# A change to a kernel

A Trainium2 kernel in raw Bass. Each change is traced through the code before it is run; then its result is given, and at the end why.

## The inputs

From the reference program:

~~~python
D_MODEL = 2048
BATCH = 1
SEQ = 256
DEPTH = 2
HEAD_DIM = 128
A_HEADS = 6
A_HALF = HEAD_DIM // 2
A_WIDTH = A_HEADS * HEAD_DIM
B_HEADS = 6
B_WIDTH = B_HEADS * HEAD_DIM
B_Q_RANK = 512
B_KV_RANK = 256
IDX_HEADS = 16
IDX_DIM = 64
TOPK_MAX = 256
C_GROUPS = 4
C_GROUP_DIM = 128
C_WIDTH = C_GROUPS * C_GROUP_DIM
CHUNK = 128
MIX_WIDTH = A_WIDTH + B_WIDTH + C_WIDTH
IN_SIZES = (A_WIDTH, A_WIDTH, A_WIDTH, B_Q_RANK, B_KV_RANK, IDX_DIM, IDX_HEADS, C_WIDTH, C_WIDTH)
IN_COLS = sum(IN_SIZES)
MEM_LEN = 256
X_HEADS = 4
X_DIM = 128
FFN_HIDDEN = ((-(-8 * D_MODEL // 3) + 255) // 256) * 256
REL_BUCKETS = 32
REL_MAX_DIST = 128
REL_HEADS = A_HEADS + B_HEADS
Q_BLOCK = 128
EPS = 1e-6
DEPTH_2 = 1
HEAD_DIM_2 = 64
N_Q_HEADS = D_MODEL // 128
N_KV_HEADS = 4
Q_PER_KV = N_Q_HEADS // N_KV_HEADS
ATTN_W = N_Q_HEADS * HEAD_DIM_2
KV_W = N_KV_HEADS * HEAD_DIM_2
WINDOW = 128
BLOCK = 128
SSM_W = D_MODEL // 2
GROUP = 16
N_GROUPS = SSM_W // GROUP
STATE = 64
NORM_EPS = 1e-6
def setup_inputs(seed=0):
    out = dict(first_inputs(seed))
    for name, value in second_inputs(seed + 1).items():
        if name != "x":
            out[name + "_2"] = value
    return out
def setup_inputs(seed=0):
    import zlib
    import numpy as np
    out = dict(_drawn_inputs(seed))
    spreads = {}
    factors = {'c_ln_g': 2.932,
     'c_ln_b': 6.368,
     'norm_w_2': 8.0,
     'q_norm_w_2': 8.0,
     'k_norm_w_2': 8.0,
     'sinks_2': 8.0,
     'A_re_2': 64.0,
     'A_im_2': 64.0,
     'log_dt_2': 64.0,
     'B_re_2': 64.0,
     'B_im_2': 64.0,
     'C_re_2': 64.0,
     'C_im_2': 64.0,
     'b_glu_2': 53.093}
    for name, (base, spread) in spreads.items():
        noise = np.random.default_rng([zlib.crc32(name.encode()), seed]).standard_normal(out[name].shape)
        drawn = base * np.exp(spread * noise) if base else spread * noise
        out[name] = __import__('jax').numpy.asarray(drawn.astype(out[name].dtype))
    for name, factor in factors.items():
        out[name] = (out[name] * factor).astype(out[name].dtype)
    return out
~~~

## The kernel

This version passes the check below. Parts that the changes do not touch are left out, as marked.

~~~python
import math
from contextlib import ExitStack
import concourse.bass as bass
import numpy as np
from concourse import mybir
F32 = mybir.dt.float32
F32R = mybir.dt.float32r
ALU = mybir.AluOpType
ACT = mybir.ActivationFunctionType
AX = mybir.AxisListType
P = 128
D = 2048
KD = D // P
T = 256
NT = T // P
L = 2
HA, HB, HX = 6, 6, 4
NIDX = 16
TOPK = 64
FF = 5632
# ... lines 21 to 25 left out
SLOTS = 4
# ... lines 27 to 31 left out
        self.units = kchunks // KU
        self.parity, self.turn = index % 2, index // 2
        self.end = unit + self.units
# ... lines 35 to 42 left out
NJ = FF // W
START = [(f"mem_{a}{l}", KD, W, form) for l in range(L) for a, form in (("k", "C"), ("v", "T"))]
MG, MU = plan(START)
LAYER = [("cq", KD, W, "T"), ("ckv", KD, 336, "T"), ("qk0", KD, W, "C"), ("qi0", 4, W, "C"), ("qi1", 4, W, "C"),
# ... lines 47 to 49 left out
MIXING = [name for name, *_ in LAYER]
# ... lines 51 to 57 left out
LG, LU = plan(LAYER)
# ... lines 59 to 82 left out
    units = [("unit", g, n) for g in groups for n in range(g.units)]
# ... lines 84 to 90 left out
def mixing_steps():
    ends, at = {}, 0
# ... lines 93 to 95 left out
    steps = [(ends[name] + (name not in ("ckv", "cu")), "out", name) for name in MIXING]
    steps += [(ends["cq"] + 2, "rs"), (ends["cq"] + 4, "rsb")]
    steps += [(ends["ckv"], "latents"), (ends["ckv"] + 3, "bq"), (ends["ckv"] + 3, "bkv")]
    at = ends["qi1"] + 2
# ... lines 100 to 102 left out
    for tag, at, pitch, late in (("b", ends["uv1"] + 2, 3, (1, 2, 3, 4)), ("a", ends["va1"] - 3, 2, (1, 2, 3, 4))):
# ... lines 104 to 112 left out
    if step in ("aL", "aT", "aV", "bL", "bT", "bV"):
        return [f"{step}{at[0]}"]
    if step in ("wL", "wT", "wV"):
# ... lines 116 to 132 left out
NCT = 8
def second_steps():
    steps = [(1, "head_rows"), (5, "head_turns")]
    for k in range(8):
        at = 6 + 2 * k
# ... lines 138 to 140 left out
    at, ends = 0, {}
    for name in names:
        at += SG[name].units
# ... lines 144 to 158 stand in the diff
SMIX = second_steps()
STURNS = [f"norm{q}" for q in range(4)] + [name for step in SMIX for name in turns_of(*step)]
STP = numbered(STURNS + ([] if len(STURNS) % 2 == 0 else ["end"]))
HIS = {n: i for i, n in enumerate(["bq", "bkv", "xV0", "xV1"] + [f"h{j}" for j in range(NJ)])}
COUNTS = {"unit": (LU, 48, MU), "acc": (LN // 2, 6, len(START) // 2), "turn": (NTP, 2, len(MTP)),
# ... lines 164 to 169 left out
class Pos:
    def __init__(self, layer, turn=None):
        self.layer, self.turn = layer, turn
    def n(self, kind, count):
        per, step, before = COUNTS[kind] if isinstance(kind, str) else (kind, 0, 0)
        if self.layer is None:
            return count
        value = self.layer * per + (before + count)
        return value if self.turn is None or not step else self.turn * step + value
# ... lines 179 to 193 left out
    _at += _n
NSC = _at
# ... lines 196 to 202 stand in the diff
        base = place[0]
        ctx.enter_context(nc.sbuf_tensor("arena", [P, (nc.sbuf_usable_end - base) // 4 - 16], F32))
        def at_offset(name, offset, shape, dt=F32):
            return nc.alloc_sbuf_tensor_at(name, shape, dt, offset=offset)
        def sb(name, shape, dt=F32):
            here = place[0]
# ... lines 209 to 227 left out
        bias = sb("bias", [P, HA + HB, T])
        ident = sb("ident", [P, P])
        mhalf = sb("mhalf", [P, 40])
        small = sb("small", [P, 384])
        spar = sb("spar", [P, NSC])
        ssm = sb("ssm", [P, 6, 32])
# ... lines 234 to 238 left out
        iota = sb("iota", [P, T])
# ... lines 240 to 244 left out
        r_at = place[0]
# ... lines 246 to 263 left out
        junk = at_offset("junk", r_at, [P, D])
        qxT = at_offset("qxT", r_at + 8192, [P, HX, T])
        sg = at_offset("sg", r_at, [P, NT, W])
# ... lines 267 to 272 stand in the diff
        oneh = at_offset("oneh", bias_at + 6144, [32, TOEP])
        relt = at_offset("relt", bias_at + 7680, [32, 12])
        memT = at_offset("memT", qp_at, [P, KD, T])
# ... lines 276 to 290 stand in the diff
        kT = at_offset("kT", r_at + 12288, [P, 4, T])
        vpad = at_offset("vpad", r_at + 16384, [P, NT, 4, 2, P])
# ... lines 293 to 300 stand in the diff
        zg = [at_offset(f"zg{n}", y_at + 4096 * n, [P, 4, T]) for n in range(2)]
# ... lines 302 to 307 left out
        sr = [at_offset(f"sr{n}", r_at + 4096 * n, [P, 4, T]) for n in range(2)]
        st = at_offset("st", r_at + 8192, [P, 4, T])
        bpad = [at_offset(f"bpad{n}", r_at + 12288 + 4096 * n, [P, 2, 4, P]) for n in range(2)]
# ... lines 311 to 316 left out
        def sem(name):
            return ctx.enter_context(nc.semaphore(name))
        raw_loaded = [sem(f"raw_loaded{s}") for s in range(SLOTS)]
# ... lines 320 to 394 left out
        ag_split = sem("ag_split")
# ... lines 396 to 403 stand in the diff
        ys_split = sem("ys_split")
# ... lines 405 to 426 left out
        one_, round_ = small[:, 248:249], small[:, 249:250]
        rsx = small[:, 250:252]
        lamp = small[:, 256:384].rearrange("p (a n) -> p a n", n=64)
        def flat(tensor):
            names = " ".join("abcd"[:len(tensor.shape) - 1])
            return tensor[tuple(slice(None) for _ in tensor.shape)].rearrange(f"p {names} -> p ({names})")
        def pcol(name, n=0):
            return par[:, PC[name].start + n:PC[name].start + n + 1]
        def take_turn(pe, pos, turn):
            pe.wait_ge(tp_read[turn % 2], pos.n("turn2", turn // 2 + 1))
            return tp[turn % 2]
        def see_turn(eng, pos, turn):
            eng.wait_ge(tp_full, pos.n("turn", turn + 1))
            return tp[turn % 2]
        def after_turn(eng, pos, turn):
            eng.wait_ge(tp_read[turn % 2], pos.n("turn2", turn // 2 + 2))
        def see_group(eng, pos, g):
            eng.wait_ge(unit_used, pos.n("unit", g.end + SLOTS))
            return (accC if g.form == "C" else acc)[g.parity]
        def after_group(eng, pos, g):
            eng.wait_ge(acc_read[g.parity], pos.n("acc", g.turn + 2))
# ... lines 448 to 452 left out
        ROUND = 1.5 * 2.0 ** 23
        PI_IN = 3.1415925
        HALF_IN = 0.49999997
# ... lines 456 to 492 left out
        def _(pe):
# ... lines 494 to 605 left out
            for layer in range(L):
# ... lines 607 to 742 left out
                def across(pos, j):
                    pe.wait_ge(gated, pos.n("gated", j + 1))
                    transposes(pos, LTP[f"h{j}"], [(c, t, hm[j % 2][:, t, c * P:(c + 1) * P])
                                                   for c in range(4) for t in range(NT)])
                def down(pos, j):
                    after_turn(pe, pos, LTP[f"h{j}"])
                    for n in range(4):
                        product(pos, LG[f"down{j}_{n}"], hTh, hTl)
                product(pos, LG["gate0"], xh, xl, unit_ready=ready)
                product(pos, LG["up0"], xh, xl)
                with pe.Fori(0, (NJ - 1) // 2) as turn:
                    here = Pos(layer, turn)
# ... lines 755 to 766 left out
            for step, *at in SMIX:
# ... lines 768 to 811 left out
                elif step == "inputs":
                    c = at[0]
                    pe.wait_ge(bc_loaded[c % 2], 16 * (c // 2 + 1))
                    if c == 0:
                        after_group(pe, pos, SG["u1"])
                    for m, part in enumerate(("re", "im")):
                        o = take_turn(pe, pos, STP[f"s{c}_{part}"])
                        for j in range(4):
                            last = nc.tensor.matmul(o[:, j, :], bpad[c % 2][:, m, j, :], uT[:, c, :],
                                                    start=True, stop=True)
                        last.then_inc(tp_full, 1)
# ... lines 823 to 828 stand in the diff
                            last = nc.tensor.matmul(o[:, 0, :], cpad[m][:, j * P:(j + 1) * P], sd[m][:, j, :],
# ... lines 830 to 842 left out
        class Splitter:
            LEAD = SLOTS - 1
            def __init__(self, split):
                self.split, self.next = split, 0
            def ahead(self, pos, g, limit=LU + SLOTS):
                while self.next < min(g.end + self.LEAD, limit):
                    self.split(pos, self.next)
                    self.next += 1
            def before(self, pos, g, n, limit):
                while self.next < min(g.unit + n + 1 + self.LEAD, limit):
                    self.split(pos, self.next)
                    self.next += 1
# ... lines 855 to 857 left out
        def _(act):
            def split(pos, u):
                s = u % SLOTS
                act.wait_ge(raw_loaded[s], pos.n("raw", 16 * (u // SLOTS + 1)))
                act.wait_ge(unit_used, pos.n("unit", u + 1))
                nc.scalar.activation(hi[s][:, :, :], raw[s][:, :, :], ACT.Copy).then_inc(hi_done, 1)
# ... lines 864 to 987 left out
            for layer in range(L):
# ... lines 989 to 994 left out
                for step, *at in MIX:
# ... lines 996 to 1041 left out
                    elif step == "ix":
# ... lines 1043 to 1048 left out
                        nc.scalar.activation(lg[n % 2][:, :, 0:P * (i + 1)], o[:, :, 0:P * (i + 1)], ACT.Relu,
                                             scale=float(64 ** -0.5)).then_inc(tp_read[LTP[f"ix{i}_{b}"] % 2], 1)
# ... lines 1051 to 1080 left out
                    elif step == "mix":
# ... lines 1082 to 1085 left out
                        else:
                            act.wait_ge(unit_used, pos.n("unit", LG["cu"].unit + 2 * n + 2 + SLOTS))
# ... lines 1088 to 1092 left out
                for i in range(NT):
                    act.wait_ge(max_ready, pos.n(14, 12 + i + 1))
                    o = see_turn(act, pos, LTP[f"xL{i}"])
                    for hd in range(HX):
                        last = nc.scalar.activation(xe[i][:, hd, :], o[:, hd, :], ACT.Exp, scale=rsx[:, i:i + 1],
                                                    bias=nmx[i][:, hd:hd + 1], accum_out=sm[i][:, hd:hd + 1])
                    last.then_inc(tp_read[LTP[f"xL{i}"] % 2], 1)
                for i in range(NT):
                    o = see_turn(act, pos, LTP[f"xT{i}"])
                    nc.scalar.activation(xz[i][:, :, :], o[:, :, :], ACT.Copy).then_inc(tp_read[LTP[f"xT{i}"] % 2], 1)
                    o = see_turn(act, pos, LTP[f"xV{i}"])
                    nc.scalar.activation(cqh[:, :, i * P:(i + 1) * P], o[:, :, 0:P], ACT.Copy).then_inc(x_hi, 1)
                squares_out(pos, 1, [LG[f"xo{n}"] for n in range(4)])
                raw_norm(pos, 2, "fpre", LTP, lambda c: pcol("f_pre_g", c), LG["gate0"])
                def gate(pos, j):
                    g = LG[f"gate{j}"]
                    units.ahead(pos, g)
                    a = see_group(act, pos, g)
                    if j:
                        act.wait_ge(gated, pos.n("gated", j))
                    else:
                        act.wait_ge(in_roots, pos.n("norm", 3 * NT))
                    for t in range(NT):
                        last = nc.scalar.activation(sg[:, t, :], a[:, t, :], ACT.Silu, scale=rs[:, t:t + 1])
                    last.then_inc(acc_read[g.parity], 1)
                def across(pos, j):
                    o = see_turn(act, pos, LTP[f"h{j}"])
# ... lines 1120 to 1133 stand in the diff
            pos = Pos(L)
            def ahead(name):
                units.ahead(pos, SG[name], SU)
            def read_out(name, out, func=ACT.Copy):
                g = SG[name]
                ahead(name)
                a = see_group(act, pos, g)
                nc.scalar.activation(out, a[:, :, :], func).then_inc(acc_read[g.parity], 1)
# ... lines 1142 to 1147 stand in the diff
            def w_exps(k):
                S = P * (k // 4 + 1)
                act.wait_ge(max_ready, pos.n(14, k + 1))
                for r in range(4):
# ... lines 1152 to 1157 stand in the diff
                elif step == "out":
                    name = at[0]
# ... lines 1160 to 1185 left out
                elif step == "head_turns":
                    for n in range(2):
                        o = see_turn(act, pos, STP[f"tq{n}"])
                        for m in range(2):
                            rows_ = slice(64 * m, 64 * m + 64)
                            last = nc.scalar.activation(QP[rows_, 4 * n:4 * n + 4, m, :], o[rows_, :, :], ACT.Copy,
                                                        scale=q_w[rows_, :])
                        last.then_inc(tp_read[STP[f"tq{n}"] % 2], 1)
                    o = see_turn(act, pos, STP["tk"])
                    nc.scalar.activation(kT[:, :, :], o[:, :, :], ACT.Copy, scale=k_w)\
                      .then_inc(tp_read[STP["tk"] % 2], 1)
                elif step == "wE":
                    w_exps(at[0])
                elif step == "wT":
# ... lines 1200 to 1202 left out
                    nc.scalar.activation(zg[k % 2][:, :, 0:S], o[:, :, 0:S], ACT.Copy)\
                      .then_inc(tp_read[STP[f"wT{k}"] % 2], 1)
                elif step == "wV":
                    k = at[0]
                    i, g = k // 4, k % 4
# ... lines 1208 to 1242 stand in the diff
                    act.wait_ge(skipped, NCT)
                    nc.scalar.activation(uT[:, half, :], uT[:, half, :], ACT.Gelu_apprx_tanh)
                    act.drain()
                    nc.scalar.activation(ysh[:, half, :], uT[:, half, :], ACT.Copy).then_inc(ys_hi, 1)
            b_glu = SC["b_glu"].start
            for n in range(2):
# ... lines 1249 to 1259 left out
                nc.scalar.activation(prh[:, 4 * n:4 * n + 4, :], sg2[:, :, :], ACT.Copy).then_inc(glu_hi, 1)
# ... lines 1261 to 1270 left out
        def _(dve):
            def split(pos, u):
                s = u % SLOTS
                dve.wait_ge(hi_done, pos.n("unit", u + 1))
                nc.vector.tensor_tensor(lo[s][:, :, :], raw[s][:, :, :], hi[s][:, :, :].bitcast(F32),
                                        ALU.subtract).then_inc(split_done, 1)
# ... lines 1277 to 1296 left out
            def branch_out(pos, k, groups, add=False):
                for n, g in enumerate(groups):
# ... lines 1299 to 1305 left out
                    part = y[:, :, n * W:(n + 1) * W]
# ... lines 1307 to 1448 left out
            for layer in range(L):
# ... lines 1450 to 1664 left out
                def across(pos, j):
                    dve.wait_ge(x_hi, pos.n("hi", HIS[f"h{j}"] + 1))
                    o = tp[LTP[f"h{j}"] % 2]
                    nc.vector.tensor_tensor(hTl[:, :, :], o[:, :, :], hTh[:, :, :].bitcast(F32), ALU.subtract)\
                      .then_inc(tp_read[LTP[f"h{j}"] % 2], 1)
                def gate(pos, j):
                    g = LG[f"up{j}"]
                    units.ahead(pos, g)
                    if j == 0:
                        nc.vector.memset(y[:, :, :], 0.0)
                        dve.wait_ge(in_roots, pos.n("norm", 3 * NT))
                    after_group(dve, pos, LG[f"gate{j}"])
                    a = see_group(dve, pos, g)
                    for t in range(NT):
                        last = nc.vector.scalar_tensor_tensor(hm[j % 2][:, t, :], a[:, t, :], rs[:, t:t + 1],
                                                              sg[:, t, :], ALU.mult, ALU.mult)
                    last.then_inc(acc_read[g.parity], 1)
                    dve.drain().then_inc(gated, 1)
                def down(pos, j):
                    for n in range(4):
                        g = LG[f"down{j}_{n}"]
                        units.ahead(pos, g)
                        a = see_group(dve, pos, g)
# ... lines 1688 to 1701 stand in the diff
            pos = Pos(L)
            def ahead(name):
                units.ahead(pos, SG[name], SU)
            dve.wait_ge(par2_loaded, 16)
            for q in range(4):
                add_quad(q, True)
# ... lines 1708 to 1715 stand in the diff
            sq = y[:, 0, :]
            nc.vector.tensor_tensor(sq, flat(qt), flat(qt), ALU.mult)
# ... lines 1718 to 1741 left out
            def w_max(k):
# ... lines 1743 to 1746 left out
                nc.vector.scalar_tensor_tensor(zg[k % 2][:, :, 0:S], o[:, :, 0:S], SCALE_A,
                                               window[:, T - S:T].unsqueeze(1).to_broadcast([P, 4, S]),
                                               ALU.mult, ALU.add).then_inc(tp_read[STP[f"wL{k}"] % 2], 1)
# ... lines 1750 to 1755 left out
                nc.vector.tensor_tensor(snk[k % 2], sinks_, mx[k % 2], ALU.subtract).then_inc(max_ready, 1)
            for step, *at in SMIX:
# ... lines 1758 to 1777 left out
                elif step == "out":
                    name = at[0]
                    n = int(name[-1])
                    if name in ("ag0", "ag1"):
# ... lines 1782 to 1785 left out
                        part = attnT[:, 4 * n:4 * n + 4, :]
                        nc.vector.tensor_tensor(part, part, sg2[:, :, :], ALU.mult).then_inc(ag_mul, 1)
# ... lines 1788 to 1791 left out
                    elif name in ("ap0", "ap1", "ap2", "ap3"):
                        g = SG[name]
                        after_group(dve, pos, SG[f"ga{n}"])
# ... lines 1795 to 1841 stand in the diff
                    for j, s in enumerate(range(4 * c, 4 * c + 4)):
                        for m in range(2):
                            nc.vector.tensor_tensor_scan(sr[m][:, j, :], ssm[:, 0, s:s + 1].to_broadcast([P, T]),
                                                         sd[m][:, j, :], 0.0, ALU.mult, ALU.add)
# ... lines 1846 to 1856 stand in the diff
                    nc.vector.tensor_tensor(sd[0][:, :, :], sd[0][:, :, :], st[:, :, :], ALU.subtract)
                    nc.vector.tensor_tensor(sd[1][:, :, :], sd[1][:, :, :], sr[1][:, :, :], ALU.add).then_inc(states, 1)
                elif step == "ys":
                    n = at[0]
                    half = slice(4 * n, 4 * n + 4)
# ... lines 1862 to 1864 left out
                elif step == "skip":
# ... lines 1866 to 1868 left out
                    nc.vector.scalar_tensor_tensor(uT[:, c, :], uT[:, c, :], spar[:, col:col + 1], o[:, 0, :],
                                                   ALU.mult, ALU.add).then_inc(tp_read[STP[f"s{c}_y"] % 2], 1)
                    dve.drain().then_inc(skipped, 1)
            for n in range(2):
# ... lines 1873 to 1889 left out
                nc.vector.tensor_tensor(prl[:, 4 * n:4 * n + 4, :], sg2[:, :, :], prh[:, 4 * n:4 * n + 4, :].bitcast(F32),
                                        ALU.subtract).then_inc(glu_split, 1)
            def merged_low(n):
                dve.wait_ge(mix_hi, pos.n(4, n + 1))
                nc.vector.tensor_tensor(xl[:, 4 * n:4 * n + 4, :], mixT[:, 4 * n:4 * n + 4, :],
                                        xh[:, 4 * n:4 * n + 4, :].bitcast(F32), ALU.subtract).then_inc(mix_split, 1)
            for n in range(4):
# ... lines 1897 to 1903 left out
                gate = gsv[:, 4 * n:4 * n + 4, :]
                nc.vector.tensor_tensor(gate, gate, a[:, :, :], ALU.mult).then_inc(acc_read[g.parity], 1)
                dve.drain()
                part = mixT[:, 4 * n:4 * n + 4, :]
                nc.vector.tensor_tensor(part, part, gate, ALU.add).then_inc(merged_done, 1)
            merged_low(3)
            for n in range(4):
# ... lines 1911 to 1913 left out
                part = h[:, :, n * W:(n + 1) * W]
                nc.vector.tensor_tensor(part, part, a[:, :, :], ALU.add).then_inc(acc_read[g.parity], 1)
        @block.gpsimd
        def _(pool):
# ... lines 1918 to 2010 left out
            pool.dma_start(sink[:, :], sinks.to_broadcast([P, NQ])).then_inc(sink_loaded, 16)
            nc.gpsimd.memset(window[:, :], 0.0)
            pool.drain()
            nc.gpsimd.affine_select(out=window[:, 0:P], in_=window[:, 0:P], compare_op=ALU.is_gt, fill=NEG, base=0,
# ... lines 2015 to 2020 stand in the diff
            roots(qrs, qss, 1.0 / 64, 40, q_roots)
def bucket_rows():
    n = np.maximum(T - 1 - np.arange(TOEP), 0)
# ... lines 2024 to 2069 left out
    return np.concatenate([cols[n] for n in PC], axis=1)
# ... lines 2071 to 2073 left out
    return np.concatenate([parts[n] for n in BR])
def second_blocks(a):
    w_in, at, blocks = a["w_in_2"], 0, {}
# ... lines 2077 to 2087 left out
def second_params(a):
    state = lambda v: np.asarray(v).reshape(32, P).T
    cols = {"norm_w": columns(a["norm_w_2"]), "mem_g": columns(a["mem_g"]), "q_w": np.tile(a["q_norm_w_2"], 2)[:, None],
            "k_w": np.tile(a["k_norm_w_2"], 2)[:, None], "b_glu": columns(a["b_glu_2"]),
            "skip": columns(a["D_skip_2"]), "A_re": state(a["A_re_2"]), "A_im": state(a["A_im_2"]),
            "log_dt": state(np.repeat(a["log_dt_2"], 64))}
    return np.concatenate([cols[n] for n in SC], axis=1)
def input_maps(a):
    out = np.zeros((NCT, P, 2, 4, P), np.float32)
    for m, b in enumerate((a["B_re_2"], a["B_im_2"])):
        for g in range(64):
            c, q = g // 8, g % 8
# ... lines 2100 to 2111 stand in the diff
    a = {n: np.asarray(v) for n, v in inputs.items()}
    stream = [units_of(a["x_wkv"][l][:, n].reshape(D, W), MG[f"mem_{'kv'[n]}{l}"]) for l in range(L) for n in range(2)]
    for l in range(L):
# ... lines 2115 to 2129 left out
        "b_pad": input_maps(a),
        "c_pack": output_maps(a),
    }
    arrays = {f"in_{n}": np.ascontiguousarray(v) for n, v in arrays.items()}
    nc = bacc.Bacc("TRN2", target_bir_lowering=False, num_devices=1)
    ins = [nc.dram_tensor(n, v.shape, F32, kind="ExternalInput").ap() for n, v in arrays.items()]
# ... lines 2136 to 2141 stand in the diff
~~~

## The check

Each version is built for the chip and then run in the instruction-level simulator with its race detector on. The run must end, and the outputs must be finite and agree with the reference within bounds. A version can fail by a data race, a semaphore race, a deadlock, NaN or inf, wrong values, a read of memory that it has not written, or a refusal by the build. The simulator fills memory that was never written with NaN and refuses most reads of bytes that still belong to an earlier tile.

## Change 1, to the kernel above

~~~diff
--- before.py
+++ after.py
@@ -144,15 +144,15 @@
         ends[name] = at
     steps = [(ends[name] + (3 if name == "ag0" else 1), "out", name) for name in names[:-1]] + \
         sorted(steps, key=lambda step: (step[0], step[-1] if len(step) == 3 else -1))
-    steps += [(23, "whole", 0), (23, "angles", 0), (24, "turns", 0), (25, "whole", 1)]
+    steps += [(0, "turns", 0), (24, "turns", 1)]
     pitch = 11.3
     for c in range(NCT):
-        scan = [(0, "inputs", c), (1, "back", c), (2, "maps", c), (2.8, "scan", c), (4, "forward", c), (5, "join", c),
+        scan = [(0, "inputs", c), (1, "back", c), (2.8, "scan", c), (4, "forward", c), (5, "join", c),
                 (7.2, "outputs", c), (7.9, "skip", c)]
         if c + 1 < NCT:
-            scan += [(5.2, "angles", c + 1), (7, "turns", c + 1)]
+            scan += [(8.1, "maps", c + 1)]
         if c + 2 < NCT:
-            scan += [(8.5, "whole", c + 2)]
+            scan += [(7, "turns", c + 2)]
         steps += [(25 + pitch * c + at * pitch / 8.2, *step) for at, *step in scan]
     steps += [(ends["gs2"] - 3, "ys", 0), (ends["gs2"] - 2.5, "ys", 1)]
     return woven([SG[name] for name in names], steps) + [("out", names[-1])]
@@ -196,7 +196,7 @@
 TOEP = 384
 NQ = 16
 def build(nc, stream, x, mem, params, rows, post_g, sparams, sinks, onehot, rel, b_pad, c_pack, out,
-          toep_scratch, mem_scratch):
+          toep_scratch, mem_scratch, turn_scratch, map_scratch):
     ctx = ExitStack()
     with ctx:
         place = [nc.sbuf_base + (-nc.sbuf_base) % 512]
@@ -267,6 +267,14 @@
         hm = [at_offset(f"hm{n}", r_at + 4096 * (1 + n), [P, NT, W]) for n in range(2)]
         rsb = sb("rsb", [P, T])
         rs_wide = sb("rs_wide", [P, NT, P])
+        made_at = r_at + 12288
+        turn_a = at_offset("turn_a", made_at, [P, 4, T])
+        turn_b = at_offset("turn_b", made_at + 4096, [P, 4, T])
+        made = [at_offset(f"made{n}", made_at + 8192 + 8192 * n, [P, 2, 4, T]) for n in range(2)]
+        craw = at_offset("craw", made_at + 8192, [P, 2, 4 * NCT, 32])
+        maps = at_offset("maps", made_at + 16384, [P, 2, 4 * NCT, 32])
+        ctmp = [at_offset(f"ctmp{n}", made_at + 4096 * n, [P, 4 * NCT, 32]) for n in range(2)]
+        assert made_at + 24576 <= place[0] + 4096
         hTh = at_offset("hTh", qp_at, [P, 4, T], F32R)
         hTl = at_offset("hTl", qp_at + 4096, [P, 4, T], F32R)
         toep = at_offset("toep", bias_at, [12, TOEP])
@@ -276,15 +284,15 @@
         memkv = at_offset("memkv", r_at + 8192, [P, L, 2, 4 * T])
         m_at = row_at
         uT = at_offset("uT", m_at, [P, NCT, T])
-        rotc = at_offset("rotc", m_at + 8192, [P, 4, T])
-        rots = at_offset("rots", m_at + 12288, [P, 4, T])
+        rotc = [at_offset("rotc0", m_at + 8192, [P, 4, T]), None]
+        rots = [at_offset("rots0", m_at + 12288, [P, 4, T]), None]
         sd = [at_offset(f"sd{n}", m_at + 16384 + 4096 * n, [P, 4, T]) for n in range(2)]
         window = at_offset("window", m_at + 24576, [P, T])
         sink = at_offset("sink", m_at + 25600, [P, NQ])
         QP = at_offset("QP", qp_at, [P, 8, 2, T])
         r_at = qp_at + 16384
-        turn_a = at_offset("turn_a", r_at + 20480, [P, 4, T])
-        turn_b = at_offset("turn_b", r_at + 41984, [P, 4, T])
+        rotc[1] = at_offset("rotc1", r_at + 20480, [P, 4, T])
+        rots[1] = at_offset("rots1", r_at + 41984, [P, 4, T])
         assert r_at + 41984 + 4096 <= nc.sbuf_usable_end - 64
         qt = at_offset("qt", r_at, [P, NT, NQ * 64])
         kv = at_offset("kv", r_at + 8192, [P, NT, W])
@@ -293,8 +301,6 @@
         attnT = at_offset("attnT", r_at + 24576, [P, 8, T])
         sg2 = at_offset("sg2", r_at + 32768, [P, 4, T])
         cpad = [at_offset(f"cpad{n}", r_at + 36864 + 2560 * n, [P, 5 * P]) for n in range(2)]
-        craw = at_offset("craw", m_at + 26240, [P, 2, 4, 32])
-        craw2 = at_offset("craw2", m_at + 25728, [P, 4, 32])
         sw = at_offset("sw", gpost_at, [P, 14, 32])
         angle_hi = at_offset("angle_hi", gpost_at + 2048, [P, 32], F32R)
         kdup = at_offset("kdup", y_at + 8192, [P, NT, 4, 2, 64])
@@ -396,8 +402,14 @@
         bc_loaded = [sem(f"bc_loaded{n}") for n in range(2)]
         whole = sem("whole")
         angles = sem("angles")
+        craw_loaded = sem("craw_loaded")
+        maps_made = sem("maps_made")
+        maps_stored = sem("maps_stored")
         maps_loaded = sem("maps_loaded")
+        maps_cleared = sem("maps_cleared")
         turned = sem("turned")
+        turns_stored = [sem(f"turns_stored{n}") for n in range(2)]
+        turns_loaded = [sem(f"turns_loaded{n}") for n in range(2)]
         states = sem("states")
         skipped = sem("skipped")
         ys_hi = sem("ys_hi")
@@ -823,6 +835,7 @@
                 elif step == "outputs":
                     c = at[0]
                     pe.wait_ge(states, c + 1)
+                    pe.wait_ge(maps_loaded, 32 * (c + 1))
                     o = take_turn(pe, pos, STP[f"s{c}_y"])
                     for j in range(4):
                         for m in range(2):
@@ -1120,14 +1133,60 @@
                     nc.scalar.activation(hTh[:, :, :], o[:, :, :], ACT.Copy).then_inc(x_hi, 1)
                 gate(pos, 0)
                 units.ahead(pos, LG["up0"])
-                with act.Fori(0, (NJ - 1) // 2) as turn:
-                    here = Pos(layer, turn)
-                    for j in (1, 2):
-                        gate(here, j)
-                        across(here, j - 1)
-                        units.ahead(here, LG[f"up{j}"])
-                        units.ahead(here, LG[f"down{j - 1}_3"])
-                units.next = LG[f"down{NJ - 2}_3"].end + units.LEAD
+                if layer < L - 1:
+                    with act.Fori(0, (NJ - 1) // 2) as turn:
+                        here = Pos(layer, turn)
+                        for j in (1, 2):
+                            gate(here, j)
+                            across(here, j - 1)
+                            units.ahead(here, LG[f"up{j}"])
+                            units.ahead(here, LG[f"down{j - 1}_3"])
+                    units.next = LG[f"down{NJ - 2}_3"].end + units.LEAD
+                else:
+                    act.dma_start(craw[:, :, :, :].rearrange("p m s w -> p (m s w)"), c_pack).then_inc(craw_loaded, 16)
+                    for j in range(1, NJ):
+                        c = j - 2
+                        makes = 0 <= c < NCT
+                        if makes:
+                            if c == 0:
+                                act.wait_ge(maps_made, 1)
+                            for half in range(2):
+                                units.before(pos, LG[f"gate{j}"], 2 * half, LU + SLOTS)
+                                act.drain()
+                                for b in range(2 * half, 2 * half + 2):
+                                    n = 4 * c + b
+                                    nc.scalar.activation(turn_a[:, b, :], iota[:, :], ACT.Copy, scale=ssm[:, 3, n:n + 1])
+                                    last = nc.scalar.activation(turn_b[:, b, :], iota[:, :], ACT.Identity,
+                                                                scale=ssm[:, 5, n:n + 1], bias=round_)
+                            last.then_inc(whole, 1)
+                        gate(pos, j)
+                        across(pos, j - 1)
+                        if makes:
+                            cos_, sin_ = made[c % 2][:, 0, :, :], made[c % 2][:, 1, :, :]
+                            units.before(pos, LG[f"up{j}"], 3, LU + SLOTS)
+                            act.wait_ge(angles, c + 1)
+                            if c == 1:
+                                act.wait_ge(maps_stored, 16)
+                            elif c > 1:
+                                act.wait_ge(turns_stored[c % 2], 16 * (c // 2))
+                            nc.scalar.activation(sin_, turn_a[:, :, :], ACT.Sin, scale=2 * math.pi)
+                            nc.scalar.activation(cos_, turn_a[:, :, :], ACT.Sin, scale=math.pi)
+                            units.before(pos, LG[f"up{j}"], 5, LU + SLOTS)
+                            act.drain()
+                            nc.scalar.activation(cos_, cos_, ACT.Square, scale=math.sqrt(2.0))
+                            act.drain()
+                            nc.scalar.activation(cos_, cos_, ACT.Identity, scale=-1.0, bias=one_).then_inc(turned, 1)
+                            units.before(pos, LG[f"up{j}"], 6, LU + SLOTS)
+                            act.wait_ge(turned, c + 1)
+                            act.dma_start(turn_scratch[c:c + 1, :, :, :].rearrange("c p m w -> (c p) (m w)"),
+                                          made[c % 2][:, :, :, :].rearrange("p m j t -> p (m j t)"))\
+                               .then_inc(turns_stored[c % 2], 16)
+                        units.ahead(pos, LG[f"up{j}"])
+                        units.ahead(pos, LG[f"down{j - 1}_3"])
+                        if j == 1:
+                            act.wait_ge(maps_made, 1)
+                            act.dma_start(map_scratch.rearrange("p m s w -> p (m s w)"),
+                                          maps[:, :, :, :].rearrange("p m s w -> p (m s w)")).then_inc(maps_stored, 16)
                 across(pos, NJ - 1)
                 squares_out(pos, 2, [LG[f"down{NJ - 1}_{n}"] for n in range(4)], added=True)
                 units.new_layer()
@@ -1142,6 +1201,8 @@
             norm(pos, 0, "norm", STP, lambda c: spar[:, SC["norm_w"].start + c:SC["norm_w"].start + c + 1], h,
                  SG["q0"])
             for n in range(2):
+                act.wait_ge(turns_stored[n], 16 * (NCT // 2))
+            for n in range(2):
                 read_out(f"q{n}", qt[:, :, n * W:(n + 1) * W])
             read_out("kv", kv[:, :, :])
             q_w, k_w = spar[:, SC["q_w"]], spar[:, SC["k_w"]]
@@ -1152,6 +1213,10 @@
                     nc.scalar.activation(ze[k % 2][:, r, 0:S], zg[k % 2][:, r, 0:S], ACT.Exp,
                                          bias=nmx[k % 2][:, r:r + 1], accum_out=sm[k % 2][:, r:r + 1])
                 nc.scalar.activation(esk[k % 2], snk[k % 2], ACT.Exp).then_inc(exp_ready, 1)
+            def load_maps(c):
+                for m in range(2):
+                    act.dma_start(cpad[m][:, :].rearrange("p (j w) -> p j w", w=160)[:, :, 0:32],
+                                  map_scratch[:, m, 4 * c:4 * c + 4, :]).then_inc(maps_loaded, 16)
             for step, *at in SMIX:
                 if step == "unit":
                     units.before(pos, *at, SU)
@@ -1208,35 +1273,29 @@
                     o = see_turn(act, pos, STP[f"wV{k}"])
                     nc.scalar.activation(attnT[:, 2 * g:2 * g + 2, i * P:(i + 1) * P], o[:, 0:2, 0:P], ACT.Copy)\
                       .then_inc(tp_read[STP[f"wV{k}"] % 2], 1)
-                elif step == "whole":
-                    c = at[0]
-                    act.drain()
-                    for j in range(4):
-                        n = 4 * c + j
-                        nc.scalar.activation(turn_a[:, j, :], iota[:, :], ACT.Copy, scale=ssm[:, 3, n:n + 1])
-                        last = nc.scalar.activation(turn_b[:, j, :], iota[:, :], ACT.Identity,
-                                                    scale=ssm[:, 5, n:n + 1], bias=round_)
-                    last.then_inc(whole, 1)
-                    if c == 0:
-                        act.dma_start(flat(bpad[0]), b_pad[0:P, :]).then_inc(bc_loaded[0], 16)
                 elif step == "turns":
                     c = at[0]
-                    if c:
-                        act.wait_ge(states, c)
-                    act.dma_start(flat(craw), c_pack[c * P:(c + 1) * P, :]).then_inc(maps_loaded, 16)
-                    act.wait_ge(angles, c + 1)
-                    nc.scalar.activation(rots[:, :, :], turn_a[:, :, :], ACT.Sin, scale=2 * math.pi)
-                    nc.scalar.activation(rotc[:, :, :], turn_a[:, :, :], ACT.Sin, scale=math.pi)
-                    act.drain()
-                    nc.scalar.activation(rotc[:, :, :], rotc[:, :, :], ACT.Square, scale=math.sqrt(2.0))
-                    act.drain()
-                    nc.scalar.activation(rotc[:, :, :], rotc[:, :, :], ACT.Identity, scale=-1.0, bias=one_)\
-                      .then_inc(turned, 1)
-                    if c + 1 < NCT:
-                        if c:
-                            after_turn(act, pos, STP[f"s{c - 1}_im"])
-                        act.dma_start(flat(bpad[(c + 1) % 2]), b_pad[(c + 1) * P:(c + 2) * P, :])\
-                           .then_inc(bc_loaded[(c + 1) % 2], 16)
+                    if c >= 2:
+                        act.wait_ge(states, c - 1)
+                    act.wait_ge(turns_stored[c % 2], 16 * (c // 2 + 1))
+                    act.dma_start(flat(rotc[c % 2]), turn_scratch[c:c + 1, :, 0, :].rearrange("c p w -> (c p) w"))\
+                       .then_inc(turns_loaded[c % 2], 16)
+                    act.dma_start(flat(rots[c % 2]), turn_scratch[c:c + 1, :, 1, :].rearrange("c p w -> (c p) w"))\
+                       .then_inc(turns_loaded[c % 2], 16)
+                    if c == 0:
+                        act.wait_ge(maps_stored, 16)
+                        act.wait_ge(maps_cleared, 1)
+                        load_maps(0)
+                    elif c == 1:
+                        for b in range(2):
+                            act.dma_start(flat(bpad[b]), b_pad[b * P:(b + 1) * P, :]).then_inc(bc_loaded[b], 16)
+                    else:
+                        after_turn(act, pos, STP[f"s{c - 2}_im"])
+                        act.dma_start(flat(bpad[c % 2]), b_pad[c * P:(c + 1) * P, :]).then_inc(bc_loaded[c % 2], 16)
+                elif step == "maps":
+                    c = at[0]
+                    see_turn(act, pos, STP[f"s{c - 1}_y"])
+                    load_maps(c)
                 elif step == "ys":
                     n = at[0]
                     half = slice(4 * n, 4 * n + 4)
@@ -1688,14 +1747,57 @@
                         nc.vector.tensor_tensor(y[:, :, n * W:(n + 1) * W], y[:, :, n * W:(n + 1) * W], a[:, :, :],
                                                 ALU.add).then_inc(acc_read[g.parity], 1)
                 gate(pos, 0)
-                with dve.Fori(0, (NJ - 1) // 2) as turn:
-                    here = Pos(layer, turn)
-                    for j in (1, 2):
-                        units.ahead(here, LG[f"gate{j}"])
-                        across(here, j - 1)
-                        gate(here, j)
-                        down(here, j - 1)
-                units.next = LG[f"down{NJ - 2}_3"].end + units.LEAD
+                if layer < L - 1:
+                    with dve.Fori(0, (NJ - 1) // 2) as turn:
+                        here = Pos(layer, turn)
+                        for j in (1, 2):
+                            units.ahead(here, LG[f"gate{j}"])
+                            across(here, j - 1)
+                            gate(here, j)
+                            down(here, j - 1)
+                    units.next = LG[f"down{NJ - 2}_3"].end + units.LEAD
+                else:
+                    def make_maps(part):
+                        gain = [ssm[:, 1 + m, :].unsqueeze(2).to_broadcast([P, 4 * NCT, 32]) for m in range(2)]
+                        first, other = ctmp[0][:, :, :], ctmp[1][:, :, :]
+                        if part == 0:
+                            dve.wait_ge(craw_loaded, 16)
+                        dve.drain()
+                        if part < 4:
+                            m = part % 2
+                            nc.vector.tensor_tensor(ctmp[m][:, :, :], craw[:, m, :, :], gain[m if part < 2 else 1 - m],
+                                                    ALU.mult)
+                        if part == 1:
+                            dve.drain()
+                            nc.vector.tensor_tensor(maps[:, 0, :, :], first, other, ALU.subtract)
+                        if part == 4:
+                            nc.vector.scalar_tensor_tensor(maps[:, 1, :, :], first, -1.0, other, ALU.mult, ALU.subtract)\
+                              .then_inc(maps_made, 1)
+                    for j in range(1, NJ):
+                        c = j - 2
+                        g = LG[f"gate{j}"]
+                        if j == 1:
+                            for part in range(5):
+                                units.before(pos, g, part, LU + SLOTS)
+                                make_maps(part)
+                        elif c < NCT:
+                            units.before(pos, g, 3, LU + SLOTS)
+                            dve.wait_ge(whole, c + 1)
+                            nc.vector.scalar_tensor_tensor(turn_a[:, :, :], turn_b[:, :, :], ROUND, turn_a[:, :, :],
+                                                           ALU.subtract, ALU.subtract)
+                            units.before(pos, g, 4, LU + SLOTS)
+                            dve.drain()
+                            for b, s in enumerate(range(4 * c, 4 * c + 4)):
+                                nc.vector.scalar_tensor_tensor(turn_a[:, b, :], iota[:, :], ssm[:, 4, s:s + 1],
+                                                               turn_a[:, b, :], ALU.mult, ALU.subtract)
+                            units.before(pos, g, 5, LU + SLOTS)
+                            dve.drain()
+                            nc.vector.tensor_scalar(turn_a[:, :, :], turn_a[:, :, :], HALF_IN, -HALF_IN, ALU.min, ALU.max)\
+                              .then_inc(angles, 1)
+                        units.ahead(pos, g)
+                        across(pos, j - 1)
+                        gate(pos, j)
+                        down(pos, j - 1)
                 across(pos, NJ - 1)
                 branch_out(pos, 2, [LG[f"down{NJ - 1}_{n}"] for n in range(4)], add=True)
                 units.new_layer()
@@ -1708,8 +1810,11 @@
             dve.drain()
             norm(pos, 0, "norm", STP, lambda c: spar[:, SC["norm_w"].start + c:SC["norm_w"].start + c + 1], h,
                  SG["q0"])
+            for n in range(2):
+                dve.wait_ge(turns_stored[n], 16 * (NCT // 2))
             for m in range(2):
-                nc.vector.memset(cpad[m][:, :], 0.0)
+                last = nc.vector.memset(cpad[m][:, :], 0.0)
+            last.then_inc(maps_cleared, 1)
             ahead("q1")
             for name in ("q0", "q1"):
                 after_group(dve, pos, SG[name])
@@ -1795,47 +1900,20 @@
                         a = see_group(dve, pos, g)
                         nc.vector.tensor_tensor(mixT[:, 4 * n:4 * n + 4, :], sg2[:, :, :], a[:, :, :], ALU.mult)\
                           .then_inc(acc_read[g.parity], 1)
-                elif step == "maps":
-                    c = at[0]
-                    dve.wait_ge(maps_loaded, 16 * (c + 1))
-                    gain = [ssm[:, 1 + m, 4 * c:4 * c + 4].unsqueeze(2).to_broadcast([P, 4, 32]) for m in range(2)]
-                    diag = [cpad[m][:, :].rearrange("p (j w) -> p j w", w=160)[:, :, 0:32] for m in range(2)]
-                    tmp = [small[:, 256:384].rearrange("p (j w) -> p j w", w=32), craw2[:, :, :]]
-                    nc.vector.tensor_tensor(tmp[0], craw[:, 0, :, :], gain[0], ALU.mult)
-                    nc.vector.tensor_tensor(tmp[1], craw[:, 1, :, :], gain[1], ALU.mult)
-                    dve.drain()
-                    nc.vector.tensor_tensor(diag[0], tmp[0], tmp[1], ALU.subtract)
-                    dve.drain()
-                    nc.vector.tensor_tensor(tmp[0], craw[:, 0, :, :], gain[1], ALU.mult)
-                    nc.vector.tensor_tensor(tmp[1], craw[:, 1, :, :], gain[0], ALU.mult)
-                    dve.drain()
-                    nc.vector.scalar_tensor_tensor(diag[1], tmp[0], -1.0, tmp[1], ALU.mult, ALU.subtract)
                 elif step == "back":
                     c = at[0]
-                    dve.wait_ge(turned, c + 1)
+                    dve.wait_ge(turns_loaded[c % 2], 32 * (c // 2 + 1))
                     o = see_turn(dve, pos, STP[f"s{c}_re"])
-                    nc.vector.tensor_tensor(sd[0][:, :, :], o[:, :, :], rotc[:, :, :], ALU.mult)
-                    nc.vector.tensor_tensor(sr[0][:, :, :], o[:, :, :], rots[:, :, :], ALU.mult)\
+                    nc.vector.tensor_tensor(sd[0][:, :, :], o[:, :, :], rotc[c % 2][:, :, :], ALU.mult)
+                    nc.vector.tensor_tensor(sr[0][:, :, :], o[:, :, :], rots[c % 2][:, :, :], ALU.mult)\
                       .then_inc(tp_read[STP[f"s{c}_re"] % 2], 1)
                     o = see_turn(dve, pos, STP[f"s{c}_im"])
-                    nc.vector.tensor_tensor(sd[1][:, :, :], o[:, :, :], rotc[:, :, :], ALU.mult)
-                    nc.vector.tensor_tensor(st[:, :, :], o[:, :, :], rots[:, :, :], ALU.mult)\
+                    nc.vector.tensor_tensor(sd[1][:, :, :], o[:, :, :], rotc[c % 2][:, :, :], ALU.mult)
+                    nc.vector.tensor_tensor(st[:, :, :], o[:, :, :], rots[c % 2][:, :, :], ALU.mult)\
                       .then_inc(tp_read[STP[f"s{c}_im"] % 2], 1)
                     dve.drain()
                     nc.vector.tensor_tensor(sd[0][:, :, :], sd[0][:, :, :], st[:, :, :], ALU.add)
                     nc.vector.tensor_tensor(sd[1][:, :, :], sd[1][:, :, :], sr[0][:, :, :], ALU.subtract)
-                elif step == "angles":
-                    c = at[0]
-                    dve.wait_ge(whole, c + 1)
-                    nc.vector.scalar_tensor_tensor(turn_a[:, :, :], turn_b[:, :, :], ROUND, turn_a[:, :, :],
-                                                   ALU.subtract, ALU.subtract)
-                    dve.drain()
-                    for j, s in enumerate(range(4 * c, 4 * c + 4)):
-                        nc.vector.scalar_tensor_tensor(turn_a[:, j, :], iota[:, :], ssm[:, 4, s:s + 1],
-                                                       turn_a[:, j, :], ALU.mult, ALU.subtract)
-                    dve.drain()
-                    nc.vector.tensor_scalar(turn_a[:, :, :], turn_a[:, :, :], HALF_IN, -HALF_IN, ALU.min, ALU.max)\
-                      .then_inc(angles, 1)
                 elif step == "scan":
                     c = at[0]
                     dve.drain()
@@ -1846,11 +1924,11 @@
                     dve.drain()
                 elif step == "forward":
                     c = at[0]
-                    nc.vector.tensor_tensor(sd[0][:, :, :], sr[0][:, :, :], rotc[:, :, :], ALU.mult)
-                    nc.vector.tensor_tensor(sd[1][:, :, :], sr[0][:, :, :], rots[:, :, :], ALU.mult)
-                    nc.vector.tensor_tensor(st[:, :, :], sr[1][:, :, :], rots[:, :, :], ALU.mult)
+                    nc.vector.tensor_tensor(sd[0][:, :, :], sr[0][:, :, :], rotc[c % 2][:, :, :], ALU.mult)
+                    nc.vector.tensor_tensor(sd[1][:, :, :], sr[0][:, :, :], rots[c % 2][:, :, :], ALU.mult)
+                    nc.vector.tensor_tensor(st[:, :, :], sr[1][:, :, :], rots[c % 2][:, :, :], ALU.mult)
                     dve.drain()
-                    nc.vector.tensor_tensor(sr[1][:, :, :], sr[1][:, :, :], rotc[:, :, :], ALU.mult)
+                    nc.vector.tensor_tensor(sr[1][:, :, :], sr[1][:, :, :], rotc[c % 2][:, :, :], ALU.mult)
                 elif step == "join":
                     c = at[0]
                     dve.drain()
@@ -2015,6 +2093,8 @@
                                     pattern=[[1, P]], channel_multiplier=-1)
             nc.gpsimd.affine_select(out=window[:, P:T], in_=window[:, P:T], compare_op=ALU.is_ge, fill=NEG, base=0,
                                     pattern=[[-1, P]], channel_multiplier=1).then_inc(window_ready, 1)
+            for n in range(2):
+                pool.wait_ge(turns_stored[n], 16 * (NCT // 2))
             nc.gpsimd.memset(flat(vpad), 0.0)
             nc.gpsimd.memset(flat(QP), 0.0)
             pool.wait_ge(q_squares, 1)
@@ -2100,12 +2180,12 @@
             out[c, 16 * q:16 * q + 16, m, q // 2, 64 * (q % 2):64 * (q % 2) + 64] = b[g].T
     return out.reshape(NCT * P, -1)
 def output_maps(a):
-    out = np.zeros((NCT, P, 2, 4, 32), np.float32)
+    out = np.zeros((P, 2, NCT, 4, 32), np.float32)
     for m, w in enumerate((a["C_re_2"], a["C_im_2"])):
         for g in range(64):
             c, q = g // 8, g % 8
-            out[c, 64 * (q % 2):64 * (q % 2) + 64, m, q // 2, 16 * (q % 2):16 * (q % 2) + 16] = w[g].T
-    return out.reshape(NCT * P, -1)
+            out[64 * (q % 2):64 * (q % 2) + 64, m, c, q // 2, 16 * (q % 2):16 * (q % 2) + 16] = w[g].T
+    return out.reshape(P, -1)
 def kernel(**inputs):
     from concourse import bacc
     from concourse.bass_utils import run_bass_kernel_spmd
@@ -2136,6 +2216,8 @@
     out = nc.dram_tensor("out", (T, D), F32, kind="ExternalOutput").ap()
     toep_scratch = nc.dram_tensor("toep_scratch", (P * 12 * TOEP,), F32, kind="Internal").ap()
     mem_scratch = nc.dram_tensor("mem_scratch", (L, P, 2 * 4 * T), F32, kind="Internal").ap()
-    build(nc, *ins, out, toep_scratch, mem_scratch)
+    turn_scratch = nc.dram_tensor("turn_scratch", (NCT, P, 2, 4 * T), F32, kind="Internal").ap()
+    map_scratch = nc.dram_tensor("map_scratch", (P, 2, 4 * NCT, 32), F32, kind="Internal").ap()
+    build(nc, *ins, out, toep_scratch, mem_scratch, turn_scratch, map_scratch)
     result = run_bass_kernel_spmd(nc, [arrays], core_ids=[0])
     return result.results[0]["out"].reshape(1, T, D)
~~~

### Trace

1. Hunks in order.
 - Schedule: `whole`/`angles` steps vanish; `turns` 0 moves to time 0, `turns` 1 to 24, `turns` c+2 to 7, `maps` c+1 to 8.1.
 - `build` gains `turn_scratch`, `map_scratch`.
 - New tiles `turn_a`, `turn_b`, `made`, `craw`, `maps`, `ctmp` from `made_at = r_at + 12288`.
 - `rotc`/`rots` become pairs; the second pair takes the former `turn_a`/`turn_b` bytes.
 - New semaphores `craw_loaded`, `maps_made`, `maps_stored`, `maps_cleared`, `turns_stored[2]`, `turns_loaded[2]`.
 - PE waits `maps_loaded` before outputs.
 - ACT and DVE unroll the last layer's FFN loop, weaving in map and angle making.
 - ACT, DVE and Pool wait `turns_stored` before second-phase writes; host `output_maps` changes layout.

2. Bytes of the new tiles, relative to the first `r_at`: `sg` 0–4096, `hm0` 4096–8192, `hm1` 8192–12288, `turn_a` 12288–16384, `turn_b` 16384–20480, `made0` 20480–28672, `made1` 28672–36864. `craw` is 2·32·32·4 = 8192 bytes, exactly `made0`; `maps` is `made1`; each `ctmp` is 4096 bytes, on `turn_a` and `turn_b`. None touches `sg`, `hm` or `junk` (0–8192). The assert bounds the end near `place[0]`. Whether `rsb` or `rs_wide` shares the last bytes depends on left-out sizes; both belong to mixing, as far as is printed.

3. Does the `c_pack` load overwrite live bytes? ACT issues it after `gate(pos, 0)`, which waited `in_roots` at 3·NT and `see_group` of gate0. The gate0 product follows every earlier PE instruction of the layer, and the norm follows the cross-attention branch. DVE touches `craw` only after `craw_loaded` reaches 16. The order is carried by those waits.

4. `make_maps`, parts 0–4. Part 0: ctmp0 = C0·g0. Part 1: ctmp1 = C1·g1, drain, maps0 = difference. Part 2: ctmp0 = C0·g1. Part 3: ctmp1 = C1·g0. Part 4: maps1 = −ctmp0 − ctmp1. Each part opens with `dve.drain()`, covering the reuse of ctmp0 and the final read. The formula is that of the removed block. Host layout (p, m, c, q, 32) flattens to 2·32·32, with s = 4c+q matching ssm's column.

5. Overlays in time. For c = 0 (j = 2) ACT waits `maps_made` 1 before writing `turn_a`, which covers ctmp, and the later `made0` write is then after the last craw read. For c = 1 `made1` covers maps: `maps_stored` 16 is awaited. For c = 2, `turns_stored[0]` ≥ 16; for c = 7, `turns_stored[1]` ≥ 48, which is stores 1, 3, 5. j runs 1..10, so c runs −1..8, and both `0 <= c < NCT` and `elif c < NCT` stop at 7. Totals are 64 per semaphore, equal to `16 * (NCT // 2)`.

6. `turn_a` across engines: ACT writes four slices, increments `whole`; DVE waits c+1, makes three drained passes, increments `angles`; ACT waits c+1 before Sin. ACT's next write follows `act.drain()` and is later in its own queue than Sin. DVE has finished reading `turn_b` by `angles`. Store DMA waits `turned` c+1, attached to the last cosine op, with drains behind it. Closed.

7. Can the weaving deadlock? From the 48-unit turn step, a j has 24 units: gate 8, up 8, down 4×2. DVE's `before(g, 3)` needs hi units through gate+6 before its `whole` wait. ACT has split only through gate+5 when it emits `whole`, but nothing of DVE's angle work gates the next: it continues into `gate(pos, j)` and `ahead`. Hi unit gate+6 needs PE to have used gate+2, already split by DVE. Down of j−2 was read by DVE in the previous trip, so PE's banks are free. ACT's `before(up, 6)` reaches up+9 and needs up+5 used; DVE is then in `gate(pos, j)`, whose `ahead(up)` supplies it. `angles` comes earlier in DVE's trip than ACT's wait. No cycle appears.

8. Does unrolling change counts? The last-layer `Pos(layer)` with real j stands for `turn*step + value`: j = 3 against turn 1, j = 1. Six groups per j keep parity; unit step 48 is a multiple of SLOTS; `hm[j % 2]` repeats. PE may stay in its Fori. `units.next` arrives by `ahead` at down9_3.end + LEAD, the value formerly assigned.

9. Second-phase reuse. ACT waits both `turns_stored` at 64 before writing `qt`, DVE before clearing `cpad`, Pool before `vpad` and `QP`. The maps store needs no separate wait, since ACT awaited `maps_stored` before storing chunk 1. The removed `turned`/`maps_loaded` waits on DVE are replaced by `turns_loaded`, 32·(c//2+1).

10. `rotc[c%2]` refill: `turns` c ≥ 2 waits `states` ≥ c−1, so chunk c−2's join is done, after its forward reads and a drain. bpad refill waits `after_turn` of s{c−2}_im, so PE has read it. Both `turns_loaded` DMAs share one semaphore, yet only the full 32 is awaited and the next pair starts after that. The Trainium skill's DMA page warns of shared counts filled by a later transfer; here the later transfer cannot be in flight.

11. `cpad` refill: `maps` c waits tp_full of s{c−1}_y, so PE's matmuls on the old blocks are complete; PE waited 32·c first. The diagonal view, 4 × 160 = 640 columns, matches the source [P, 4, 32]. `load_maps(0)` waits `maps_cleared`, on the last of two in-order memsets. `maps` c+1 (8.1) lies after outputs c (7.2) and before outputs c+1, so no wait inverts.

12. Early `rotc0`/`rots0` at time 0, bytes `m_at+8192`..16384: does something live there during attention? Printed neighbours `uT`, `sd`, `window`, `sink` are disjoint. Where `ze` lies is left out, so no fault is claimed. `rotc1` covers vpad's upper half at time 24; the removed `whole` 0 wrote those bytes at 23, after ACT had seen the last wV turn. Closed by ACT's own order.

13. Are `ssm`, `iota` ready in FFN of layer 1? Their writers are left out. The printed second-phase ACT start contains no preparation, and the step list names none, so preparation before the layers fits the print.

14. DMA shapes: `(c p) (m w)` and `p (m j t)` are both [128, 2048]; reloads are [128, 1024]. The operands of each new DVE and ACT op are SBUF fp32 tiles.

15. Forecast: no printed line yields a fault. The riskiest access is the `made`/`craw`/`maps` overlay, closed by `maps_made`, `maps_stored` and `turns_stored`; the residue is the left-out placement around `rotc0` and the preparation of `ssm`.

Verdict before the run: it passes the check (chance of passing: 77 in 100).

### Result

The version passed the check.

## Why change 1 passed

A near version failed with a data race:

~~~text
RaceCondition: Single-core race (core 0)
WRITE(vpad_137) without proper synchronization with prior op READ(made0_111) that updates turns_stored0 to 64, but this WRITE only waited on turns_stored0 >= 48. The prior op is SDMA packets on HWDGE queue of Activation (qActDynamicHW) engines 0,1,2,3,4,5,6,7,8,9,10,11,12,13,14,15 (#17 on engine 0).
Prior Instruction I-16833 : ACT DMACopy wait:S[turned]>=7 out=[dt.float32@turn_scratch_set+1572864:[[2048, 128], [1, 2048]]] in=[dt.float32@made0_111_set:[[2048, 128], [1, 2048]]] queue=qActDynamicHW mode=Copy oob_is_err=True cce_op=AluOpType.bypass single_packet=False ant_dge_precooked=True  update:S[turns_stored0]+=16
[cut]
~~~

From that version to this one:

~~~diff
--- before.py
+++ after.py
@@ -1202,4 +1202,6 @@
                  SG["q0"])
             for n in range(2):
+                act.wait_ge(turns_stored[n], 16 * (NCT // 2))
+            for n in range(2):
                 read_out(f"q{n}", qt[:, :, n * W:(n + 1) * W])
             read_out("kv", kv[:, :, :])
@@ -1809,4 +1811,6 @@
             norm(pos, 0, "norm", STP, lambda c: spar[:, SC["norm_w"].start + c:SC["norm_w"].start + c + 1], h,
                  SG["q0"])
+            for n in range(2):
+                dve.wait_ge(turns_stored[n], 16 * (NCT // 2))
             for m in range(2):
                 last = nc.vector.memset(cpad[m][:, :], 0.0)
@@ -2090,4 +2094,6 @@
             nc.gpsimd.affine_select(out=window[:, P:T], in_=window[:, P:T], compare_op=ALU.is_ge, fill=NEG, base=0,
                                     pattern=[[-1, P]], channel_multiplier=1).then_inc(window_ready, 1)
+            for n in range(2):
+                pool.wait_ge(turns_stored[n], 16 * (NCT // 2))
             nc.gpsimd.memset(flat(vpad), 0.0)
             nc.gpsimd.memset(flat(QP), 0.0)
~~~

The easiest place to break is the reuse of `made` by the second phase. Each store into `turn_scratch` reads `made[c % 2]` by DMA, and nothing on Pool's own queue tells it when that read has ended. Pool later clears `vpad`, which by the message shares bytes with `made0`.

The closing line is `pool.wait_ge(turns_stored[n], 16 * (NCT // 2))`, placed before both memsets. With `NCT = 8` it asks for 64 on each semaphore: four stores of 16, chunks 0, 2, 4, 6 on the first and 1, 3, 5, 7 on the second.

The near version lacked it. Its message names `WRITE(vpad_137)` against the read of `made0_111` that takes `turns_stored0` to 64, while the write was ordered only after 48. The store waited `turned` >= 7 and writes at 1572864 = 6 × 262144, so it is chunk 6. The 48 is likely inherited from ACT's `act.wait_ge(turns_stored[c % 2], 16 * (c // 2))` at c = 6, which covers only chunks 0, 2 and 4.

The deciding rule, from the DMA skill page and the message alike, is that a DMA's full completion count shows its accesses to be over, and a smaller count on that semaphore does not.

The trace in hindsight. The forecast was right. Step 9 decided it: Pool waits for both `turns_stored` at 64 before `vpad` and `QP`, and `vpad` is the tile written in the near version's message.

In step 4's "s = 4c+q" the q is the layout's axis of length 4, which `output_maps` indexes by `q // 2` with its own q = `g % 8`; the step is true. Step 9 is false where it says that the `maps_loaded` wait on DVE is replaced by `turns_loaded`: only the `turned` wait is, and `maps_loaded` is now awaited on PE, in `pe.wait_ge(maps_loaded, 32 * (c + 1))`.

Step 12's claim that ACT "had seen the last wV turn" before time 24 rests on left-out schedule lines, and its doubt about `rotc0` rests on the left-out place of `ze`. Step 13's `ssm` and `iota` preparation and step 2's end of `made` near `rsb` also rest on left-out lines. The pass settles these for the simulator; a chip run is not run.

To carry over. When a change adds DMA stores from a scratch tile whose bytes a later phase reuses under other names, check that each engine writing there is first ordered after the last store's full count, by its own wait or through another engine's, on every alternating semaphore whose stores read those bytes; an earlier reuse wait covers only earlier stores.
